# Vector engine order in the two attention phases: softmax row-sum chains interleaved with the low-half fills of the transposed probabilities

A Trainium2 kernel in raw Bass, reviewed for correctness before it was run.

## The reference

~~~python
import math
import jax
import jax.numpy as jnp
from jax import lax
import numpy as np
D_MODEL = 1024
BATCH = 1
SEQ = 1024
DEPTH = 1
GRID_W = 64
CTX_LEN = 256
MLA_HEADS = 8
MLA_NOPE = 64
MLA_ROPE = 32
MLA_QK = MLA_NOPE + MLA_ROPE
MLA_V = 64
Q_LORA = 256
KV_LORA = 128
SWA_HEADS = 8
SWA_KV_HEADS = 2
SWA_GROUP = SWA_HEADS // SWA_KV_HEADS
SWA_HD = 64
WINDOW = 128
BLOCK = 128
MIX_W = MLA_HEADS * MLA_V + SWA_HEADS * SWA_HD
IN_SIZES = (Q_LORA, KV_LORA, MLA_ROPE, SWA_HEADS * SWA_HD, SWA_KV_HEADS * SWA_HD, SWA_KV_HEADS * SWA_HD)
IN_W = Q_LORA + KV_LORA + MLA_ROPE + SWA_HEADS * SWA_HD + 2 * SWA_KV_HEADS * SWA_HD
D_FF = 4 * D_MODEL
ROPE_THETA = 10000.0
EPS = 1e-6
NEG_INF = -1e30
MLA_SCALE = 1.0 / math.sqrt(MLA_QK)
SWA_SCALE = 1.0 / math.sqrt(SWA_HD)
kernel_name = "hybrid_mla_swa_dit_block"
def rmsnorm(x, g):
    xf = x.astype(jnp.float32)
    y = xf * lax.rsqrt(jnp.mean(xf * xf, axis=-1, keepdims=True) + EPS)
    return (y * g.astype(jnp.float32)).astype(x.dtype)
def modulation(cond, w_mod, b_mod):
    m = jax.nn.silu(cond) @ w_mod + b_mod
    return jnp.split(m, 6, axis=-1)
def modulate(x, g, shift, scale):
    return rmsnorm(x, g) * (1.0 + scale) + shift
def axial_rope(rows, rot_dim):
    n_freq = rot_dim // 4
    inv = ROPE_THETA ** (-jnp.arange(n_freq, dtype=jnp.float32) / n_freq)
    row = jnp.repeat(jnp.arange(rows, dtype=jnp.float32), GRID_W)
    col = jnp.tile(jnp.arange(GRID_W, dtype=jnp.float32), rows)
    ang = jnp.concatenate([row[:, None] * inv, col[:, None] * inv], axis=-1)
    return jnp.cos(ang), jnp.sin(ang)
def apply_rope(x, cos, sin):
    half = x.shape[-1] // 2
    x1, x2 = x[..., :half], x[..., half:]
    c = cos[None, :, None, :].astype(x.dtype)
    s = sin[None, :, None, :].astype(x.dtype)
    return jnp.concatenate([x1 * c - x2 * s, x2 * c + x1 * s], axis=-1)
def project(h, w_in, g_q_a, w_uq, g_kv_a, w_ukv, g_mla_q, g_mla_k, g_swa_q, g_swa_k, rope):
    B, n, _ = h.shape
    z = h @ w_in
    offs = []
    acc = 0
    for sz in IN_SIZES[:-1]:
        acc += sz
        offs.append(acc)
    cq, ckv, kr, qs, ks, vs = jnp.split(z, offs, axis=-1)
    q_m = (rmsnorm(cq, g_q_a) @ w_uq).reshape(B, n, MLA_HEADS, MLA_QK)
    q_m = rmsnorm(q_m, g_mla_q)
    kv = (rmsnorm(ckv, g_kv_a) @ w_ukv).reshape(B, n, MLA_HEADS, MLA_NOPE + MLA_V)
    k_nope, v_m = kv[..., :MLA_NOPE], kv[..., MLA_NOPE:]
    k_rope = jnp.broadcast_to(kr[:, :, None, :], (B, n, MLA_HEADS, MLA_ROPE))
    k_m = rmsnorm(jnp.concatenate([k_nope, k_rope], axis=-1), g_mla_k)
    q_s = rmsnorm(qs.reshape(B, n, SWA_HEADS, SWA_HD), g_swa_q)
    k_s = rmsnorm(ks.reshape(B, n, SWA_KV_HEADS, SWA_HD), g_swa_k)
    v_s = vs.reshape(B, n, SWA_KV_HEADS, SWA_HD)
    if rope is not None:
        (cos_m, sin_m), (cos_s, sin_s) = rope
        q_m = jnp.concatenate([q_m[..., :MLA_NOPE], apply_rope(q_m[..., MLA_NOPE:], cos_m, sin_m)], axis=-1)
        k_m = jnp.concatenate([k_m[..., :MLA_NOPE], apply_rope(k_m[..., MLA_NOPE:], cos_m, sin_m)], axis=-1)
        q_s = apply_rope(q_s, cos_s, sin_s)
        k_s = apply_rope(k_s, cos_s, sin_s)
    return q_m, k_m, v_m, q_s, k_s, v_s
def mla_latent(q, k_lat, v_lat, k_ctx, v_ctx):
    B, S = q.shape[0], q.shape[1]
    nb = S // BLOCK
    k_all = jnp.concatenate([k_ctx, k_lat], axis=1)
    v_all = jnp.concatenate([v_ctx, v_lat], axis=1)
    qb = q.reshape(B, nb, BLOCK, MLA_HEADS, MLA_QK).transpose(1, 0, 2, 3, 4)
    def one_block(qblk):
        s = jnp.einsum('bqhd,bkhd->bhqk', qblk, k_all, preferred_element_type=jnp.float32) * MLA_SCALE
        p = jax.nn.softmax(s, axis=-1).astype(v_all.dtype)
        return jnp.einsum('bhqk,bkhd->bqhd', p, v_all)
    out = lax.map(one_block, qb)
    return out.transpose(1, 0, 2, 3, 4).reshape(B, S, MLA_HEADS * MLA_V)
def mla_context(q, k, v):
    B, n = q.shape[0], q.shape[1]
    s = jnp.einsum('bqhd,bkhd->bhqk', q, k, preferred_element_type=jnp.float32) * MLA_SCALE
    p = jax.nn.softmax(s, axis=-1).astype(v.dtype)
    return jnp.einsum('bhqk,bkhd->bqhd', p, v).reshape(B, n, MLA_HEADS * MLA_V)
def swa_latent(q, k, v, k_ctx, v_ctx, sink):
    B, S = q.shape[0], q.shape[1]
    nb = S // BLOCK
    n_ctx = k_ctx.shape[1]
    qb = q.reshape(B, nb, BLOCK, SWA_KV_HEADS, SWA_GROUP, SWA_HD)
    pad = ((0, 0), (BLOCK, BLOCK), (0, 0), (0, 0))
    kp = jnp.pad(k, pad).reshape(B, nb + 2, BLOCK, SWA_KV_HEADS, SWA_HD)
    vp = jnp.pad(v, pad).reshape(B, nb + 2, BLOCK, SWA_KV_HEADS, SWA_HD)
    kband = jnp.concatenate([kp[:, :-2], kp[:, 1:-1], kp[:, 2:]], axis=2)
    vband = jnp.concatenate([vp[:, :-2], vp[:, 1:-1], vp[:, 2:]], axis=2)
    blk = jnp.arange(nb)[:, None] * BLOCK
    qpos = blk + jnp.arange(BLOCK)[None, :]
    kpos = blk - BLOCK + jnp.arange(3 * BLOCK)[None, :]
    valid = ((jnp.abs(qpos[:, :, None] - kpos[:, None, :]) <= WINDOW)
             & (kpos[:, None, :] >= 0) & (kpos[:, None, :] < S))
    s_band = jnp.einsum('bnqhgd,bnkhd->bnhgqk', qb, kband, preferred_element_type=jnp.float32) * SWA_SCALE
    s_band = jnp.where(valid[None, :, None, None], s_band, NEG_INF)
    s_ctx = jnp.einsum('bnqhgd,bkhd->bnhgqk', qb, k_ctx, preferred_element_type=jnp.float32) * SWA_SCALE
    s_sink = jnp.broadcast_to(
        sink.astype(jnp.float32).reshape(SWA_KV_HEADS, SWA_GROUP)[None, None, :, :, None, None],
        s_band.shape[:-1] + (1,))
    p = jax.nn.softmax(jnp.concatenate([s_band, s_ctx, s_sink], axis=-1), axis=-1)
    p_band = p[..., :3 * BLOCK].astype(v.dtype)
    p_ctx = p[..., 3 * BLOCK:3 * BLOCK + n_ctx].astype(v.dtype)
    out = (jnp.einsum('bnhgqk,bnkhd->bnqhgd', p_band, vband)
           + jnp.einsum('bnhgqk,bkhd->bnqhgd', p_ctx, v_ctx))
    return out.reshape(B, S, SWA_HEADS * SWA_HD)
def swa_context(q, k, v, sink):
    B, n = q.shape[0], q.shape[1]
    qg = q.reshape(B, n, SWA_KV_HEADS, SWA_GROUP, SWA_HD)
    s = jnp.einsum('bqhgd,bkhd->bhgqk', qg, k, preferred_element_type=jnp.float32) * SWA_SCALE
    s_sink = jnp.broadcast_to(
        sink.astype(jnp.float32).reshape(SWA_KV_HEADS, SWA_GROUP)[None, :, :, None, None],
        s.shape[:-1] + (1,))
    p = jax.nn.softmax(jnp.concatenate([s, s_sink], axis=-1), axis=-1)[..., :n].astype(v.dtype)
    return jnp.einsum('bhgqk,bkhd->bqhgd', p, v).reshape(B, n, SWA_HEADS * SWA_HD)
def squared_relu_mlp(h, w1, w2):
    a = jax.nn.relu(h @ w1)
    return (a * a) @ w2
def setup_inputs(seed: int = 0) -> dict:
    key = jax.random.key(seed)
    ks = jax.random.split(key, 24)
    f32 = jnp.float32
    def w(k, shape, fan_in):
        return jax.random.normal(k, shape, f32) * (fan_in ** -0.5)
    def gain(k, shape):
        return 1.0 + 0.1 * jax.random.normal(k, shape, f32)
    L = DEPTH
    return {
        "x": jax.random.normal(ks[0], (BATCH, SEQ, D_MODEL), f32),
        "c": jax.random.normal(ks[1], (BATCH, D_MODEL), f32),
        "ctx": jax.random.normal(ks[2], (BATCH, CTX_LEN, D_MODEL), f32),
        "c_ctx": jax.random.normal(ks[3], (D_MODEL,), f32),
        "w_mod": w(ks[4], (L, D_MODEL, 6 * D_MODEL), D_MODEL),
        "b_mod": 0.01 * jax.random.normal(ks[5], (L, 6 * D_MODEL), f32),
        "g_attn": gain(ks[6], (L, D_MODEL)),
        "w_in": w(ks[7], (L, D_MODEL, IN_W), D_MODEL),
        "g_q_a": gain(ks[8], (L, Q_LORA)),
        "w_uq": w(ks[9], (L, Q_LORA, MLA_HEADS * MLA_QK), Q_LORA),
        "g_kv_a": gain(ks[10], (L, KV_LORA)),
        "w_ukv": w(ks[11], (L, KV_LORA, MLA_HEADS * (MLA_NOPE + MLA_V)), KV_LORA),
        "g_mla_q": gain(ks[12], (L, MLA_QK)),
        "g_mla_k": gain(ks[13], (L, MLA_QK)),
        "g_swa_q": gain(ks[14], (L, SWA_HD)),
        "g_swa_k": gain(ks[15], (L, SWA_HD)),
        "swa_sink": 0.5 * jax.random.normal(ks[16], (L, SWA_HEADS), f32),
        "w_out": w(ks[17], (L, MIX_W, D_MODEL), MIX_W),
        "g_mlp": gain(ks[18], (L, D_MODEL)),
        "w_mlp1": w(ks[19], (L, D_MODEL, D_FF), D_MODEL),
        "w_mlp2": w(ks[20], (L, D_FF, D_MODEL), D_FF),
    }
def reference(x, c, ctx, c_ctx, w_mod, b_mod, g_attn, w_in, g_q_a, w_uq, g_kv_a, w_ukv,
              g_mla_q, g_mla_k, g_swa_q, g_swa_k, swa_sink, w_out, g_mlp, w_mlp1, w_mlp2):
    rows = x.shape[1] // GRID_W
    rope = (axial_rope(rows, MLA_ROPE), axial_rope(rows, SWA_HD))
    for i in range(DEPTH):
        sh1, sc1, g1, sh2, sc2, g2 = [m[:, None, :] for m in modulation(c, w_mod[i], b_mod[i])]
        csh1, csc1, cg1, csh2, csc2, cg2 = modulation(c_ctx, w_mod[i], b_mod[i])
        h_lat = modulate(x, g_attn[i], sh1, sc1)
        h_ctx = modulate(ctx, g_attn[i], csh1, csc1)
        proj_args = (w_in[i], g_q_a[i], w_uq[i], g_kv_a[i], w_ukv[i],
                     g_mla_q[i], g_mla_k[i], g_swa_q[i], g_swa_k[i])
        qm_l, km_l, vm_l, qs_l, ks_l, vs_l = project(h_lat, *proj_args, rope)
        qm_c, km_c, vm_c, qs_c, ks_c, vs_c = project(h_ctx, *proj_args, None)
        mix_lat = jnp.concatenate([
            mla_latent(qm_l, km_l, vm_l, km_c, vm_c),
            swa_latent(qs_l, ks_l, vs_l, ks_c, vs_c, swa_sink[i]),
        ], axis=-1)
        x = x + g1 * (mix_lat @ w_out[i])
        x = x + g2 * squared_relu_mlp(modulate(x, g_mlp[i], sh2, sc2), w_mlp1[i], w_mlp2[i])
        if i + 1 < DEPTH:
            mix_ctx = jnp.concatenate([
                mla_context(qm_c, km_c, vm_c),
                swa_context(qs_c, ks_c, vs_c, swa_sink[i]),
            ], axis=-1)
            ctx = ctx + cg1 * (mix_ctx @ w_out[i])
            ctx = ctx + cg2 * squared_relu_mlp(modulate(ctx, g_mlp[i], csh2, csc2), w_mlp1[i], w_mlp2[i])
    return x
_drawn_inputs = setup_inputs
def setup_inputs(seed=0):
    import zlib
    import numpy as np
    out = dict(_drawn_inputs(seed))
    spreads = {}
    factors = {'b_mod': 3.18,
     'g_attn': 5.921,
     'g_q_a': 8.0,
     'g_mla_q': 8.0,
     'g_mla_k': 8.0,
     'g_swa_q': 8.0,
     'g_swa_k': 8.0,
     'swa_sink': 8.0}
    for name, (base, spread) in spreads.items():
        noise = np.random.default_rng([zlib.crc32(name.encode()), seed]).standard_normal(out[name].shape)
        drawn = base * np.exp(spread * noise) if base else spread * noise
        out[name] = jnp.asarray(drawn.astype(out[name].dtype))
    for name, factor in factors.items():
        out[name] = (out[name] * factor).astype(out[name].dtype)
    return out
~~~

## The kernel before

This version passed the check below.

Parts that the change does not touch are left out, as marked.

~~~python
from contextlib import ExitStack
import concourse.bass as bass
from concourse import mybir
F32 = mybir.dt.float32
F32R = mybir.dt.float32r
ALU = mybir.AluOpType
ACT = mybir.ActivationFunctionType
AX = mybir.AxisListType
P = 128
BANK = 512
D = 1024
KC = D // P
SEQ = 1024
CTX = 256
NT = (SEQ + CTX) // P
NCT = CTX // P
NB = SEQ // P
HEADS = 8
NOPE, ROPE, QK, VD = 64, 32, 96, 64
QL, KVL = 256, 128
SH, SKV, SD = 8, 2, 64
IN_W = QL + KVL + ROPE + SH * SD + 2 * SKV * SD
FF = 4096
NF = FF // P
KALL = SEQ + CTX
EPS = 1e-6
MLA_SCALE = QK ** -0.5
SWA_SCALE = SD ** -0.5
NS = SH + SKV
ZCH = ((0, 416), (416, 928), (928, 1184))
SPILLS = 7
UNITK = 5
GRP = SH // SKV
class Chain:
    def __init__(self, eng, sem):
        self.eng, self.sem, self.n, self.base = eng, sem, 0, 0
    def __call__(self, ins):
        self.n += 1
        ins.then_inc(self.sem, 1)
        self.eng.wait_ge(self.sem, self.base + self.n)
    def enter(self, turn, per):
        self.start, self.per = self.base + self.n, per
        self.base, self.n = self.start + turn * per, 0
    def leave(self, turns):
        assert self.n == self.per, ("instructions per turn", self.n)
        self.base, self.n = self.start + turns * self.per, 0
def bc(ap, n):
    return ap.unsqueeze(len(ap.shape)).to_broadcast(tuple(ap.shape) + (n,))
def mid(ap, n):
    return ap.unsqueeze(1).to_broadcast((ap.shape[0], n, ap.shape[1]))
def flat(ap):
    return ap.rearrange("p a b -> p (a b)")
def modulation_phase(nc, A, scr, w_in, w_uq, w_kv):
    NW = 6 * D
    WR = 3
    with ExitStack() as ctx:
        sb = lambda n, s, d=F32: ctx.enter_context(nc.sbuf_tensor(n, s, d))
        sem = lambda n: ctx.enter_context(nc.semaphore(n))
        wm = sb("m_w", [P, WR, NW])
        cc = sb("m_c", [P, KC, 2])
        ex = sb("m_e", [P, KC, 2])
        sT = sb("m_s", [P, KC, 32])
        bm = sb("m_b", [P, 3, BANK])
        mo = sb("m_o", [P, 3, BANK])
        ps = ctx.enter_context(nc.psum_tensor("m_ps", [P, 3, BANK], F32))
        c_loaded = sem("m_c_loaded")
        b_loaded = sem("m_b_loaded")
        w_loaded = [sem(f"m_w_loaded{i}") for i in range(WR)]
        cleared = sem("m_cleared")
        exped = sem("m_exped")
# ... lines 71 to 75 left out
        PR = 3
# ... lines 77 to 119 left out
        def _(dve):
            link = Chain(dve, chain)
            dve.wait_ge(exped, 1)
            link(nc.vector.tensor_scalar_add(flat(ex[:, :, :]), flat(ex[:, :, :]), 1.0))
            link(nc.vector.reciprocal(flat(ex[:, :, :]), flat(ex[:, :, :])))
            dve.wait_ge(cleared, 1)
            nc.vector.tensor_tensor(sT[:, :, 0:2], cc[:, :, :], ex[:, :, :], ALU.mult).then_inc(silu_ready, 1)
# ... lines 127 to 130 left out
            dve.wait_ge(b_loaded, 128)
            nc.vector.tensor_tensor(flat(mo[:, :, :]), flat(ps[:, :, :]), flat(bm[:, :, :]), ALU.add).then_inc(summed, 1)
        @block.tensor
        def _(pe):
# ... lines 135 to 142 left out
def token_phase(nc, A, scr):
    with ExitStack() as ctx:
        sb = lambda n, s, d=F32: ctx.enter_context(nc.sbuf_tensor(n, s, d))
        sem = lambda n: ctx.enter_context(nc.semaphore(n))
# ... lines 147 to 195 left out
        ps = ctx.enter_context(nc.psum_tensor("t_ps", [P, 8, BANK], F32))
        TB, UB = 3, 5
# ... lines 198 to 249 left out
        def _(sp):
# ... lines 251 to 254 left out
            def load_tab(t, b):
                sp.dma_start(tab[:, b, :], A["rope"][bass.ds(t * P, P), :]).then_inc(tab_loaded[b], 16)
            def step(t, b, load=True):
                if load and not (isinstance(t, int) and t > NT - 3):
# ... lines 259 to 343 left out
        def _(act):
# ... lines 345 to 350 left out
            def hi_fills(t):
                for k in range(3, 10):
# ... lines 353 to 364 left out
                    else:
                        ins = nc.scalar.activation(flat(sK[:, 0, :, :]), src[:, 0:SKV * P], ACT.Copy)
                    ins.then_inc(hi_ready, 1)
            def high_x(t):
                act.wait_ge(hv_ready, t + 1)
# ... lines 370 to 438 left out
        def _(dve):
            V = nc.vector
            link = Chain(dve, v_chain)
            def x_norm(e, t, b):
                dve.wait_ge(squared, e + 1)
                V.tensor_scalar(stx[:, :], stx[:, :], 1.0 / D, EPS, ALU.mult, ALU.add).then_inc(var_ready, 1)
                dve.wait_ge(root_ready, e + 1)
                link(V.reciprocal(stx[:, :], stx[:, :]))
                if not (isinstance(t, int) and t == 0):
                    dve.wait_ge(h_ready, t)
                V.tensor_scalar(flat(xn[:, :, :]), xt[:, b, :], stx[:, 0:1], None, ALU.mult).then_inc(xn_ready, 1)
            def modulate(t, fill0, cond, banks):
                for f in range(2):
# ... lines 452 to 455 left out
                dve.wait_ge(emptied, fill0 + 2)
                V.tensor_tensor(xn[:, :, :], xn[:, :, :], bc(mcol[:, 0, cond, :], P), ALU.add).then_inc(hv_ready, 1)
                dve.wait_ge(h_hi, t + 1)
                V.tensor_tensor(flat(hT[1][:, :, :]), flat(xn[:, :, :]), flat(hT[0][:, :, :]).bitcast(F32),
                                ALU.subtract).then_inc(h_ready, 1)
            def lo_fills(t):
                for k in range(3, 10):
# ... lines 463 to 475 left out
                    else:
                        ins = V.tensor_tensor(flat(sK[:, 1, :, :]), src[:, 0:SKV * P], flat(sK[:, 0, :, :]).bitcast(F32),
                                              ALU.subtract)
                    ins.then_inc(emptied, 1)
            def c_norm(e, b):
                zs = zs2[:, b, :]
                dve.wait_ge(squared, e + 1)
                V.tensor_scalar(stc[:, 0:1], stc[:, 0:1], 1.0 / QL, EPS, ALU.mult, ALU.add)
                V.tensor_scalar(stc[:, 1:2], stc[:, 1:2], 1.0 / KVL, EPS, ALU.mult, ALU.add).then_inc(var_ready, 1)
                dve.wait_ge(root_ready, e + 1)
                link(V.reciprocal(stc[:, :], stc[:, :]))
# ... lines 487 to 490 left out
            def step(t, b):
# ... lines 492 to 504 left out
                V.tensor_scalar(stn[:, 0:16], stn[:, 0:16], 1.0 / QK, EPS, ALU.mult, ALU.add)
                V.tensor_scalar(stn[:, 16:26], stn[:, 16:26], 1.0 / SD, EPS, ALU.mult, ALU.add).then_inc(var_ready, 1)
                if not (isinstance(t, int) and t >= NT - 2):
                    x_norm(EV(t, 1), t + 2, b)
# ... lines 509 to 531 left out
                for r in range(2):
                    ins = V.tensor_tensor(sn[:, SH + r::2, :], ros[:, SH:NS, :], bc(stn[:, 24:26], SD), ALU.mult)
                ins.then_inc(normed, 1)
                if not last:
                    c_norm(EV(t, 2), 1 - b)
# ... lines 537 to 555 left out
        def _(pe):
            MM = nc.tensor.matmul
# ... lines 558 to 576 left out
            def project(t, heads_of):
                pe.wait_ge(h_ready, t + 1)
                for j, (lo, hi) in enumerate(ZCH):
                    if not (isinstance(t, int) and t == 0):
                        pe.wait_ge(z_copied, t * 3 + j - 2)
                    for k in range(KC):
# ... lines 583 to 585 left out
                        if j == 0 and k < 7 and heads_of is not None:
                            fill_heads(heads_of, k + 3)
                    ins.then_inc(z_ready, 1)
            def step(t, b):
                first = isinstance(t, int) and t == 0
# ... lines 591 to 597 left out
                for j in range(4):
# ... lines 599 to 608 left out
                    else:
                        for i, (a, w) in enumerate(((0, 0), (0, 1), (1, 0))):
                            ins = MM(ps[:, UB + bank, :], cT[a][:, 2, :], w_kv[w][:, (j - 2) * BANK:(j - 1) * BANK],
                                     start=(i == 0), stop=(i == 2))
                    ins.then_inc(u_ready, 1)
                if not last:
                    project(t + 1, None if first else t)
# ... lines 616 to 632 left out
def swa_phase(nc, A, scr, mix, rs):
    with ExitStack() as ctx:
        sb = lambda n, s, d=F32: ctx.enter_context(nc.sbuf_tensor(n, s, d))
        sem = lambda n: ctx.enter_context(nc.semaphore(n))
        NKEY = UNITK * P
        UPI = 2 * SKV
# ... lines 639 to 652 left out
        ps = ctx.enter_context(nc.psum_tensor("s_ps", [P, 8, BANK], F32))
        TB, OB = 3, 6
# ... lines 655 to 666 left out
        out_low = sem("s_out_low")
        out_done = sem("s_out_done")
        v_chain = sem("s_v_chain")
        block = ctx.enter_context(nc.Block())
        NU = SKV * NB
        def tile_at(hh, kt):
            return P * (kt if hh == 1 else (kt + 3 if kt < 2 else kt - 2))
        FILLS = (((0, 0, 4, 0),), ((1, 0, 4, 0),), ((0, 4, 1, 0), (1, 4, 1, P)))
        @block.sync
        def _(sp):
            def load(j, u, n, wait=True):
                kv, blk, b = u // 2, j * 2 + u % 2, u
                if wait:
                    sp.wait_ge(out_ready, n - UPI + 1)
                col = blk * P
                sp.dma_start(qs[:, b, :].bitcast(F32), scr["sq"][bass.ds(blk + NCT, 1), :, kv * GRP * P:(kv + 1) * GRP * P]
                             .rearrange("a p c -> p (a c)")).then_inc(loaded[b], 16)
                sp.dma_start(kb[:, b, :, 0:CTX].bitcast(F32),
                             scr["sk"][kv, :, :, 0:CTX].rearrange("i p c -> p i c")).then_inc(loaded[b], 16)
                sp.dma_start(kb[:, b, :, CTX:NKEY].bitcast(F32),
                             scr["sk"][kv, :, :, bass.ds(col + CTX, 3 * P)].rearrange("i p c -> p i c")).then_inc(loaded[b], 16)
                sp.dma_start(vb[:, b, 0:NCT, :].bitcast(F32),
                             scr["sv"][0:NCT, :, kv * P:(kv + 1) * P].rearrange("a p c -> p a c")).then_inc(loaded[b], 16)
                sp.dma_start(vb[:, b, NCT:UNITK, :].bitcast(F32),
                             scr["sv"][bass.ds(blk + NCT, 3), :, kv * P:(kv + 1) * P].rearrange("a p c -> p a c")).then_inc(loaded[b], 16)
                if u < 2:
                    if wait:
                        sp.wait_ge(masked, n * 4 - 4)
                    sp.dma_start(mask[:, u, CTX:CTX + 3 * P],
                                 A["mask"][bass.ds(blk, 1)].rearrange("a p c -> p (a c)")).then_inc(mask_loaded[u], 16)
            sp.dma_start(ident[:, :], A["ident"]).then_inc(consts, 16)
            sp.dma_start(sink[:, :], A["swa_sink"].partition_broadcast(P).rearrange("p a n -> p (a n)")).then_inc(consts, 16)
# ... lines 699 to 709 left out
        def _(act):
            def hi_fill(s, k, kind):
# ... lines 712 to 714 left out
                for hh, kt0, nk, at in FILLS[k]:
                    ins = nc.scalar.activation(pT[0][:, ub, kt0:kt0 + nk, 2 * pair + hh, :],
                                               ps[:, TB + k, at:at + nk * P].rearrange("p (k c) -> p k c", k=nk), ACT.Copy)
                ins.then_inc(hi_ready, 1)
            def out_low_copy(n, b):
                act.wait_ge(out_ready, n + 1)
                nc.scalar.activation(ot[:, b, :], ps[SD:P, OB + b, :], ACT.Copy).then_inc(out_low, 1)
            def step(s, kind, head=True, tail=True, lag=True):
                if tail:
# ... lines 724 to 727 left out
                if head:
                    act.wait_ge(shift_ready, s + 1)
                    nb, ds, se, sm = (x[:, kind % 2, :] for x in (nb2, ds2, se2, sm2))
                    nc.scalar.activation(se, ds, ACT.Exp)
                    for hh in range(2):
                        ins = nc.scalar.activation(pr[:, kind % 2, hh, :], pr[:, kind % 2, hh, :], ACT.Exp, bias=nb[:, hh:hh + 1],
                                                   accum_out=sm[:, hh:hh + 1])
                    ins.then_inc(exped, 1)
            def s_half(s, kind):
                return base_unit[0] + (kind - 1) // 2
            base_unit = [0]
            act.wait_ge(cleared, 4)
            SPI = 2 * UPI
            for kind in range(SPI):
                s = kind
                step(s, kind, tail=s > 0, lag=(s - 1) // 2 >= 2)
                if s >= 3 and s % 2 == 1:
                    out_low_copy((s - 3) // 2, ((s - 3) // 2) % 2)
            with act.Fori(1, NB // 2) as j:
                base_unit[0] = j * UPI
                for kind in range(SPI):
                    step(j * SPI + kind, kind)
                    if kind % 2 == 1:
                        out_low_copy(j * UPI + (kind - 3) // 2, ((kind - 3) // 2) % 2)
            S = 2 * NU
            step(S, 0, head=False)
            out_low_copy(NU - 1, 1)
        @block.vector
        def _(dve):
            V = nc.vector
            link = Chain(dve, v_chain)
            def out(n, b, kv, blk):
                dve.wait_ge(out_low, n + 1)
                for r in range(2):
                    c0 = 4 + 2 * kv
                    V_ = V.tensor_tensor(mix[SD * r:SD * r + SD, c0:c0 + 2, bass.ds(blk * P, P)],
                                         ps[0:SD, OB + b, :].rearrange("p (g r c) -> p r g c", r=2, c=P)[:, r, :, :],
                                         ot[:, b, :].rearrange("p (g r c) -> p r g c", r=2, c=P)[:, r, :, :], ALU.add)
                V_.then_inc(out_done, 1)
            def lo_fill(s, k, kind):
                n = s * 3 + k
                pair, ub = kind % 2, (kind // 2) % 2
                dve.wait_ge(hi_ready, n + 1)
                for hh, kt0, nk, at in FILLS[k]:
                    ins = V.tensor_tensor(pT[1][:, ub, kt0:kt0 + nk, 2 * pair + hh, :],
                                          ps[:, TB + k, at:at + nk * P].rearrange("p (k c) -> p k c", k=nk),
                                          pT[0][:, ub, kt0:kt0 + nk, 2 * pair + hh, :].bitcast(F32), ALU.subtract)
                ins.then_inc(emptied, 1)
            def head(s, kind, blk, j):
                kv, pair, b = (kind // 4) % 2, kind % 2, (kind // 2) % 2
                h0 = kv * GRP + 2 * pair
                mx, nb, ds = (x[:, pair, :] for x in (mx2, nb2, ds2))
                if kv == 0 and pair == 0:
                    dve.wait_ge(mask_loaded[b], j * 16 + 16)
                dve.wait_ge(scored, s * 2 + 2)
                V.tensor_scalar(nb[:, :], sink[:, h0:h0 + 2], -1.0, None, ALU.mult)
                for hh in range(2):
                    m = mask[:, b, CTX:] if hh == 0 else mask[:, b, 0:NKEY]
                    src = ps[:, 0:3, :].rearrange("p a b -> p (a b)")[:, P + hh * NKEY:P + (hh + 1) * NKEY]
                    ins = V.tensor_tensor_reduce(out=pr[:, pair, hh, :], in0=src, in1=m, scale=1.0, scalar=sink[:, h0 + hh:h0 + hh + 1],
                                                 op0=ALU.add, op1=ALU.max, accum_out=mx[:, hh:hh + 1])
                ins.then_inc(masked, 2)
                dve.wait_ge(masked, s * 2 + 2)
                V.tensor_scalar(nb[:, :], mx[:, :], -1.0, None, ALU.mult)
                V.tensor_tensor(ds[:, :], sink[:, h0:h0 + 2], mx[:, :], ALU.subtract).then_inc(shift_ready, 1)
            def sums(s, kind, blk):
                kv, pair = (kind // 4) % 2, kind % 2
                h0 = kv * GRP + 2 * pair
                se, sm = (x[:, pair, :] for x in (se2, sm2))
                dve.wait_ge(exped, s + 1)
                link(V.tensor_tensor(sm[:, :], sm[:, :], se[:, :], ALU.add))
                link(V.reciprocal(sm[:, :], sm[:, :]))
                link(V.tensor_scalar(rs[:, bass.ds(blk, 1), HEADS + h0:HEADS + h0 + 2].rearrange("p a b -> p (a b)"),
                                     sm[:, :], 1.0, None, ALU.mult))
            def body(j, s0, kinds, first):
                for kind in kinds:
                    s, blk = s0 + kind, j * 2 + (kind // 2) % 2
                    if kind == 0:
                        pkind, pblk, pj = 7, j * 2 - 1, j
                    else:
                        pkind, pblk = kind - 1, j * 2 + ((kind - 1) // 2) % 2
                    has_prev = not (first and kind == 0)
                    head(s, kind, blk, j)
                    if has_prev:
                        sums(s - 1, pkind, pblk)
                        for k in range(3):
                            lo_fill(s - 1, k, pkind)
                    if kind % 2 == 1 and not (first and kind < 3):
                        un = (kind - 3) // 2
                        if un >= 0:
                            out(s0 // 2 + un if isinstance(s0, int) else j * UPI + un, un % 2, un // 2, j * 2 + un % 2)
                        else:
                            out(j * UPI - 1, 1, 1, j * 2 - 1)
            dve.wait_ge(consts, 32)
            dve.wait_ge(cleared, 4)
            SPI = 2 * UPI
            body(0, 0, range(SPI), True)
            with dve.Fori(1, NB // 2) as j:
                link.enter(j - 1, 3 * SPI)
                body(j, j * SPI, range(SPI), False)
                link.leave(NB // 2 - 1)
            S, last = 2 * NU, NB // 2
            sums(S - 1, 7, NB - 1)
            for k in range(3):
                lo_fill(S - 1, k, 7)
            out(NU - 1, 1, 1, NB - 1)
        @block.tensor
        def _(pe):
            def scores(s, kind, n, turn, wait):
                b, pair = kind // 2, kind % 2
                flat_ps = ps[:, 0:3, :].rearrange("p a b -> p (a b)")
                if pair == 0:
                    pe.wait_ge(loaded[b], turn * 80 + 80)
                if wait:
                    pe.wait_ge(masked, s * 2)
                for hh in range(2):
                    q = qs[:, b, (2 * pair + hh) * P:(2 * pair + hh + 1) * P]
                    base = P + hh * NKEY
                    ctx_at, band_at = (base + 3 * P, base) if hh == 0 else (base, base + CTX)
                    for at, lo, hi in ((band_at, CTX, NKEY), (ctx_at, 0, CTX)):
                        for i in range(2):
                            ins = nc.tensor.matmul(flat_ps[:, at:at + hi - lo], q, kb[:, b, i, lo:hi],
                                                   start=(i == 0), stop=(i == 1))
                    ins.then_inc(scored, 1)
            def transposes(s, kind, wait):
                pe.wait_ge(exped, s + 1)
                for k in range(3):
                    if wait:
                        pe.wait_ge(emptied, s * 3 + k - 2)
                    for hh, kt0, nk, at in FILLS[k]:
                        for kt in range(kt0, kt0 + nk):
                            c = tile_at(hh, kt)
                            last = nc.tensor.transpose(ps[:, TB + k, at + (kt - kt0) * P:at + (kt - kt0 + 1) * P],
                                                       pr[:, kind % 2, hh, c:c + P], ident[:, :])
                    last.then_inc(filled, 1)
            def values(n, ub, uv, s_end, wait):
                pe.wait_ge(emptied, s_end)
                if wait:
                    pe.wait_ge(out_done, n - 1)
                for kt in range(UNITK):
                    for i in range(2):
                        last = nc.tensor.matmul(ps[:, OB + ub, :], vb[:, uv, kt, :], pT[i][:, ub, kt, :, :].rearrange("p g c -> p (g c)"),
                                                start=(kt == 0 and i == 0), stop=(kt == UNITK - 1 and i == 1))
                last.then_inc(out_ready, 1)
            SPI = 2 * UPI
            def body(j, s0, turn0, first):
                for kind in range(SPI):
                    s = s0 + kind
                    turn = turn0
                    scores(s, kind, None, turn, not (first and kind == 0))
                    if not (first and kind == 0):
                        transposes(s - 1, (kind - 1) % SPI, not (first and kind == 1))
                    if kind % 2 == 1 and not (first and kind == 1):
                        un = (kind - 3) // 2
# ... lines 882 to 885 left out
            with pe.Fori(1, NB // 2) as j:
                body(j, j * SPI, j, False)
            S = 2 * NU
            transposes(S - 1, 7, True)
            values(NU - 1, 1, UPI - 1, NU * 6, True)
def mla_phase(nc, A, scr, mix, rs):
    with ExitStack() as ctx:
        sb = lambda n, s, d=F32: ctx.enter_context(nc.sbuf_tensor(n, s, d))
        sem = lambda n: ctx.enter_context(nc.semaphore(n))
# ... lines 895 to 899 left out
        pT = [sb(f"l_pT{i}", [P, 2, NT, 2, P], F32R) for i in range(2)]
        ot = sb("l_ot", [VD, 2 * P])
        nb = sb("l_nb", [P, 2])
        sm = sb("l_sm", [P, 4])
        inv = sb("l_inv", [P, 2])
        ps = ctx.enter_context(nc.psum_tensor("l_ps", [P, 8, BANK], F32))
        fps = ps[:, 0:5, :].rearrange("p a b -> p (a b)")
        TB, OB = 5, 7
# ... lines 908 to 917 left out
        out_low = sem("l_out_low")
        out_done = sem("l_out_done")
        v_chain = sem("l_v_chain")
        block = ctx.enter_context(nc.Block())
        TILES = ((0, 4), (4, 8), (8, 10))
        SPI = 2 * NB
        TURNS = HEADS // 2
        S = HEADS * NB
# ... lines 926 to 942 left out
        def _(pe):
# ... lines 944 to 970 left out
            def values(u, ukind, half, wait):
                b, ub = (ukind // 4) % 2, ukind % 2
                if half == 0:
                    pe.wait_ge(emptied, u * 6 + 6)
                    if wait:
                        pe.wait_ge(out_done, u)
                for t in range(NT):
                    last = nc.tensor.matmul(ps[:, OB, 0:2 * P], vb[:, b, t, :],
                                            pT[half][:, ub, t, :, :].rearrange("p q c -> p (q c)"),
                                            start=(half == 0 and t == 0), stop=(half == 1 and t == NT - 1))
                if half == 1:
                    last.then_inc(out_ready, 1)
            def turn(j, s0, u0, first):
                for kind in range(SPI):
                    s = s0 + kind
                    scores(s, kind, j, not (first and kind < 2))
                    prev = (kind - 1) % SPI
                    if not (first and kind == 0):
                        for k in range(2):
                            fill(s - 1, prev, k, not (first and kind == 1))
                    if not (first and kind < 3):
                        uk = (kind - 3) // 2
                        half = 0 if kind % 2 == 1 else 1
                        values(u0 + uk, uk % 8, half, not (first and uk == 0))
                    if not (first and kind == 0):
                        fill(s - 1, prev, 2, True)
            pe.wait_ge(consts, 16)
            turn(0, 0, 0, True)
            with pe.Fori(1, TURNS) as j:
                turn(j, j * SPI, j * 8, False)
            for k in range(2):
                fill(S - 1, SPI - 1, k, True)
            values(S // 2 - 2, 6, 1, True)
            fill(S - 1, SPI - 1, 2, True)
            values(S // 2 - 1, 7, 0, True)
            values(S // 2 - 1, 7, 1, True)
        @block.scalar
        def _(act):
# ... lines 1009 to 1016 left out
            def turn(s0, u0, first):
                for kind in range(SPI):
                    s = s0 + kind
                    prev = (kind - 1) % SPI
                    if not (first and kind == 0):
                        if prev % 2 == 0 and not (first and kind < 5):
                            act.wait_ge(out_ready, u0 + (kind - 1) // 2 - 1)
                        for k in range(2):
                            hi_fill(s - 1, prev, k)
                    act.wait_ge(shift_ready, s + 1)
                    odd, at = kind % 2, (kind % 2) * KALL
                    parts = ((0, 256), (256, KALL)) if odd else ((1024, KALL), (0, 1024))
                    for (lo, hi), c, done in zip(parts, (odd, 2 + odd), (shared_read, exped)):
                        nc.scalar.activation(pr[:, odd, lo:hi], fps[:, at + lo:at + hi], ACT.Exp,
                                             bias=nb[:, odd:odd + 1], accum_out=sm[:, c:c + 1]).then_inc(done, 1)
                    if not (first and kind == 0):
                        hi_fill(s - 1, prev, 2)
                    if kind % 2 == 0 and not (first and kind < 4):
                        low(u0 + (kind - 4) // 2)
            def low(u):
                act.wait_ge(out_ready, u + 1)
                nc.scalar.activation(ot[:, :], ps[VD:P, OB, 0:2 * P], ACT.Copy).then_inc(out_low, 1)
            turn(0, 0, True)
            with act.Fori(1, TURNS) as j:
                turn(j * SPI, j * 8, False)
            for k in range(3):
                hi_fill(S - 1, SPI - 1, k)
            low(S // 2 - 2)
            low(S // 2 - 1)
        @block.vector
        def _(dve):
            V = nc.vector
            link = Chain(dve, v_chain)
            def lo_fill(s, kind, k):
                n_par = (kind * 3 + k) % 2
                ub, q2 = (kind // 2) % 2, kind % 2
                lo, hi = TILES[k]
                dve.wait_ge(hi_ready, s * 3 + k + 1)
                V.tensor_tensor(pT[1][:, ub, lo:hi, q2, :],
                                ps[:, TB + n_par, 0:(hi - lo) * P].rearrange("p (t c) -> p t c", c=P),
                                pT[0][:, ub, lo:hi, q2, :].bitcast(F32), ALU.subtract).then_inc(emptied, 1)
            def out(u, h, uk):
                r, q0 = (uk // 4) % 2, (uk % 4) * 2 * P
                dve.wait_ge(out_low, u + 1)
                V.tensor_tensor(mix[VD * r:VD * r + VD, bass.ds(h, 1), q0:q0 + 2 * P].rearrange("p a c -> p (a c)"),
                                ps[0:VD, OB, 0:2 * P], ot[:, :], ALU.add).then_inc(out_done, 1)
            def total(s, kind, j):
                dve.wait_ge(exped, s + 1)
                c = kind % 2
                link(V.tensor_tensor(inv[:, c:c + 1], sm[:, c:c + 1], sm[:, 2 + c:3 + c], ALU.add))
                link(V.reciprocal(inv[:, c:c + 1], inv[:, c:c + 1]))
                V.tensor_scalar(rs[:, kind % NB, bass.ds(j * 2 + kind // NB, 1)], inv[:, c:c + 1], 1.0, None, ALU.mult)
            def turn(j, s0, u0, first):
                for kind in range(SPI):
                    s = s0 + kind
                    prev = (kind - 1) % SPI
                    pj = j - 1 if kind == 0 else j
                    dve.wait_ge(scored, s + 1)
                    V.tensor_reduce(nb[:, kind % 2:kind % 2 + 1], fps[:, (kind % 2) * KALL:(kind % 2 + 1) * KALL],
                                    AX.X, ALU.max, negate=True).then_inc(shift_ready, 1)
                    if not (first and kind == 0):
                        for k in range(2):
                            lo_fill(s - 1, prev, k)
                        total(s - 1, prev, pj)
                        lo_fill(s - 1, prev, 2)
                    if kind % 2 == 0 and not (first and kind < 4):
                        uk = (kind - 4) // 2
                        out(u0 + uk, j - 1 if uk < 0 else j, uk % 8)
            turn(0, 0, 0, True)
            with dve.Fori(1, TURNS) as j:
                link.enter(j - 1, 2 * SPI)
                turn(j, j * SPI, j * 8, False)
                link.leave(TURNS - 1)
            total(S - 1, SPI - 1, TURNS - 1)
            for k in range(3):
                lo_fill(S - 1, SPI - 1, k)
            out(S // 2 - 2, TURNS - 1, 6)
            out(S // 2 - 1, TURNS - 1, 7)
def out_phase(nc, A, scr, mix, rs, h2):
    with ExitStack() as ctx:
        sb = lambda n, s, d=F32: ctx.enter_context(nc.sbuf_tensor(n, s, d))
        sem = lambda n: ctx.enter_context(nc.semaphore(n))
        WR = 4
        w_out = [sb(f"o_w{i}", [P, KC, D], F32R) for i in range(2)]
        raw = sb("o_raw", [P, WR, D])
        ident = sb("o_ident", [P, P])
        g1 = sb("o_g1", [P, D])
        mcol = sb("o_mcol", [P, 2, KC])
        gcol = sb("o_gcol", [P, KC])
        rb = sb("o_rb", [P, HEADS + SH, VD])
        mn = sb("o_mn", [P, KC, P])
        mT = h2
        xt = sb("o_x", [P, D])
        x1 = sb("o_x1", [P, D])
        xn = sb("o_xn", [P, KC, P])
        st = sb("o_st", [P, 1])
        ps = ctx.enter_context(nc.psum_tensor("o_ps", [P, 8, BANK], F32))
        BB, TB = 0, 4
        YB = (2, 6)
        consts = sem("o_consts")
        w_loaded = [sem(f"o_w_loaded{i}") for i in range(WR)]
        w_hi = sem("o_w_hi")
        w_lo = sem("o_w_lo")
        x_loaded = sem("o_x_loaded")
        widened = sem("o_widened")
        spread = sem("o_spread")
# ... lines 1123 to 1166 left out
        def _(pool):
            for t in range(NB):
                if t:
                    pool.wait_ge(spread, 2 * t)
                nc.gpsimd.tensor_copy(rb[:, :, :], bc(rs[:, t, :], VD)).then_inc(widened, 1)
        @block.scalar
        def _(act):
# ... lines 1174 to 1195 left out
        def _(dve):
            V = nc.vector
# ... lines 1198 to 1203 left out
            def scale_mix(t):
                if t:
                    dve.wait_ge(m_ready, t)
                for f in range(2):
                    dve.wait_ge(spread, 2 * t + f + 1)
                    V.tensor_tensor(mn[:, 4 * f:4 * f + 4, :], ps[:, BB + f, :].rearrange("p (k c) -> p k c", k=4),
                                    mix[:, 4 * f:4 * f + 4, t * P:(t + 1) * P], ALU.mult).then_inc(scaled, 1)
            def low_mix(t):
                dve.wait_ge(m_hi, t + 1)
# ... lines 1213 to 1223 left out
            for t in range(NB):
# ... lines 1225 to 1229 left out
                dve.wait_ge(x_loaded, 16 * t + 16)
                V.tensor_tensor(x1[:, :], x1[:, :], xt[:, :], ALU.add).then_inc(x1_ready, 1)
                dve.wait_ge(squared, t + 1)
                V.tensor_scalar(st[:, :], st[:, :], 1.0 / D, EPS, ALU.mult, ALU.add).then_inc(var_ready, 1)
                dve.wait_ge(root_ready, t + 1)
                link(V.reciprocal(st[:, :], st[:, :]))
                V.tensor_scalar(flat(xn[:, :, :]), x1[:, :], st[:, 0:1], None, ALU.mult).then_inc(xn_ready, 1)
                if t + 2 < NB:
                    scale_mix(t + 2)
# ... lines 1239 to 1243 left out
                dve.wait_ge(scaled_h, 2 * t + 2)
                V.tensor_tensor(xn[:, :, :], xn[:, :, :], bc(mcol[:, 0, :], P), ALU.add).then_inc(hv_ready, 1)
                dve.wait_ge(h_hi, t + 1)
                V.tensor_tensor(h2[1][:, :, t * P:(t + 1) * P], xn[:, :, :], h2[0][:, :, t * P:(t + 1) * P].bitcast(F32),
# ... lines 1248 to 1288 left out
def mlp_phase(nc, A, scr, h2, out):
    with ExitStack() as ctx:
        sb = lambda n, s, d=F32: ctx.enter_context(nc.sbuf_tensor(n, s, d))
        sem = lambda n: ctx.enter_context(nc.semaphore(n))
        FC = 4
        NCH = NF // FC
# ... lines 1295 to 1304 left out
        ps = ctx.enter_context(nc.psum_tensor("f_ps", [P, 8, BANK], F32))
# ... lines 1306 to 1326 left out
        def _(sp):
            def load_w1(g, wait=True):
                if wait:
                    sp.wait_ge(w1_ready, g)
                sp.dma_start(w1r[:, :, :], w1_dram[bass.ds(g, 1)].rearrange("f p k c -> p (f k) c")).then_inc(w1_loaded, 16)
            def load_w2(g, wait=True):
                if wait:
                    sp.wait_ge(w2_ready, g)
                sp.dma_start(w2r[:, :], w2_dram[bass.ds(g, 1)].rearrange("f p n -> p (f n)")).then_inc(w2_loaded, 16)
            load_w1(0, wait=False)
            load_w2(0, wait=False)
# ... lines 1338 to 1379 left out
        def _(dve):
            V = nc.vector
# ... lines 1382 to 1385 left out
            def turn(ch, g0, first, last):
# ... lines 1387 to 1399 left out
                for t in range(NB):
# ... lines 1401 to 1406 left out
                    dve.wait_ge(gated, n + 1)
                    V.tensor_tensor(acc[:, t, :], acc[:, t, :], tmp[:, :], ALU.add).then_inc(added, 1)
            w1_low(0, 0)
            dve.wait_ge(consts, 16)
# ... lines 1411 to 1451 left out
def layer(nc, A, out):
    scratch = lambda n, s: nc.dram_tensor(f"scratch_{n}", s, F32, kind="Internal").ap()
# ... lines 1454 to 1464 left out
    with ExitStack() as ctx:
        h2 = [ctx.enter_context(nc.sbuf_tensor(f"h2_{i}", [P, KC, SEQ], F32R)) for i in range(2)]
        with ExitStack() as inner:
            mix = inner.enter_context(nc.sbuf_tensor("mix", [P, KC, SEQ], F32))
            rs = inner.enter_context(nc.sbuf_tensor("rs", [P, NB, HEADS + SH], F32))
# ... lines 1470 to 1473 left out
INS = ["x", "c", "ctx", "c_ctx", "w_mod", "b_mod", "g_attn", "w_in", "g_q_a", "w_uq", "g_kv_a", "w_ukv", "g_mla_q",
# ... lines 1475 to 1494 left out
def kernel(**inputs):
# ... lines 1496 to 1502 left out
    A = {n: nc.dram_tensor(f"in_{n}", v.shape, mybir.dt.from_np(v.dtype), kind="ExternalInput").ap() for n, v in host.items()}
    out = nc.dram_tensor("out_0", (1, SEQ, D), F32, kind="ExternalOutput").ap()
# ... lines 1505 to 1508 left out
~~~

## The change

The short dependent chains that turn softmax sums into reciprocals made the Vector engine wait after every small instruction. `Chain` gains `mark` and `reach`, so an instruction can be counted now and waited for later. In `swa_phase` and `mla_phase` each of the three `lo_fill` subtractions is placed behind one link of the chain, so useful work covers the link's latency. Arithmetic, buffers and cross-engine semaphores stay the same.

~~~diff
--- before.py
+++ after.py
@@ -36,8 +36,13 @@
         self.eng, self.sem, self.n, self.base = eng, sem, 0, 0
     def __call__(self, ins):
         self.n += 1
         ins.then_inc(self.sem, 1)
+        self.eng.wait_ge(self.sem, self.base + self.n)
+    def mark(self, ins):
+        self.n += 1
+        ins.then_inc(self.sem, 1)
+    def reach(self):
         self.eng.wait_ge(self.sem, self.base + self.n)
     def enter(self, turn, per):
         self.start, self.per = self.base + self.n, per
         self.base, self.n = self.start + turn * per, 0
@@ -759,12 +764,12 @@
             def out(n, b, kv, blk):
                 dve.wait_ge(out_low, n + 1)
                 for r in range(2):
                     c0 = 4 + 2 * kv
-                    V_ = V.tensor_tensor(mix[SD * r:SD * r + SD, c0:c0 + 2, bass.ds(blk * P, P)],
-                                         ps[0:SD, OB + b, :].rearrange("p (g r c) -> p r g c", r=2, c=P)[:, r, :, :],
-                                         ot[:, b, :].rearrange("p (g r c) -> p r g c", r=2, c=P)[:, r, :, :], ALU.add)
-                V_.then_inc(out_done, 1)
+                    ins = V.tensor_tensor(mix[SD * r:SD * r + SD, c0:c0 + 2, bass.ds(blk * P, P)],
+                                          ps[0:SD, OB + b, :].rearrange("p (g r c) -> p r g c", r=2, c=P)[:, r, :, :],
+                                          ot[:, b, :].rearrange("p (g r c) -> p r g c", r=2, c=P)[:, r, :, :], ALU.add)
+                ins.then_inc(out_done, 1)
             def lo_fill(s, k, kind):
                 n = s * 3 + k
                 pair, ub = kind % 2, (kind // 2) % 2
                 dve.wait_ge(hi_ready, n + 1)
@@ -789,17 +794,23 @@
                 ins.then_inc(masked, 2)
                 dve.wait_ge(masked, s * 2 + 2)
                 V.tensor_scalar(nb[:, :], mx[:, :], -1.0, None, ALU.mult)
                 V.tensor_tensor(ds[:, :], sink[:, h0:h0 + 2], mx[:, :], ALU.subtract).then_inc(shift_ready, 1)
-            def sums(s, kind, blk):
+            def sums_and_low(s, kind, blk):
                 kv, pair = (kind // 4) % 2, kind % 2
                 h0 = kv * GRP + 2 * pair
                 se, sm = (x[:, pair, :] for x in (se2, sm2))
                 dve.wait_ge(exped, s + 1)
-                link(V.tensor_tensor(sm[:, :], sm[:, :], se[:, :], ALU.add))
-                link(V.reciprocal(sm[:, :], sm[:, :]))
-                link(V.tensor_scalar(rs[:, bass.ds(blk, 1), HEADS + h0:HEADS + h0 + 2].rearrange("p a b -> p (a b)"),
-                                     sm[:, :], 1.0, None, ALU.mult))
+                link.mark(V.tensor_tensor(sm, sm, se, ALU.add))
+                lo_fill(s, 0, kind)
+                link.reach()
+                link.mark(V.reciprocal(sm, sm))
+                lo_fill(s, 1, kind)
+                link.reach()
+                link.mark(V.tensor_scalar(rs[:, bass.ds(blk, 1), HEADS + h0:HEADS + h0 + 2].rearrange("p a b -> p (a b)"),
+                                          sm, 1.0, None, ALU.mult))
+                lo_fill(s, 2, kind)
+                link.reach()
             def body(j, s0, kinds, first):
                 for kind in kinds:
                     s, blk = s0 + kind, j * 2 + (kind // 2) % 2
                     if kind == 0:
@@ -808,11 +819,9 @@
                         pkind, pblk = kind - 1, j * 2 + ((kind - 1) // 2) % 2
                     has_prev = not (first and kind == 0)
                     head(s, kind, blk, j)
                     if has_prev:
-                        sums(s - 1, pkind, pblk)
-                        for k in range(3):
-                            lo_fill(s - 1, k, pkind)
+                        sums_and_low(s - 1, pkind, pblk)
                     if kind % 2 == 1 and not (first and kind < 3):
                         un = (kind - 3) // 2
                         if un >= 0:
                             out(s0 // 2 + un if isinstance(s0, int) else j * UPI + un, un % 2, un // 2, j * 2 + un % 2)
@@ -826,11 +835,9 @@
                 link.enter(j - 1, 3 * SPI)
                 body(j, j * SPI, range(SPI), False)
                 link.leave(NB // 2 - 1)
             S, last = 2 * NU, NB // 2
-            sums(S - 1, 7, NB - 1)
-            for k in range(3):
-                lo_fill(S - 1, k, 7)
+            sums_and_low(S - 1, 7, NB - 1)
             out(NU - 1, 1, 1, NB - 1)
         @block.tensor
         def _(pe):
             def scores(s, kind, n, turn, wait):
@@ -1059,14 +1066,19 @@
                 r, q0 = (uk // 4) % 2, (uk % 4) * 2 * P
                 dve.wait_ge(out_low, u + 1)
                 V.tensor_tensor(mix[VD * r:VD * r + VD, bass.ds(h, 1), q0:q0 + 2 * P].rearrange("p a c -> p (a c)"),
                                 ps[0:VD, OB, 0:2 * P], ot[:, :], ALU.add).then_inc(out_done, 1)
-            def total(s, kind, j):
+            def total_and_low(s, kind, j):
                 dve.wait_ge(exped, s + 1)
                 c = kind % 2
-                link(V.tensor_tensor(inv[:, c:c + 1], sm[:, c:c + 1], sm[:, 2 + c:3 + c], ALU.add))
-                link(V.reciprocal(inv[:, c:c + 1], inv[:, c:c + 1]))
+                link.mark(V.tensor_tensor(inv[:, c:c + 1], sm[:, c:c + 1], sm[:, 2 + c:3 + c], ALU.add))
+                lo_fill(s, kind, 0)
+                link.reach()
+                link.mark(V.reciprocal(inv[:, c:c + 1], inv[:, c:c + 1]))
+                lo_fill(s, kind, 1)
+                link.reach()
                 V.tensor_scalar(rs[:, kind % NB, bass.ds(j * 2 + kind // NB, 1)], inv[:, c:c + 1], 1.0, None, ALU.mult)
+                lo_fill(s, kind, 2)
             def turn(j, s0, u0, first):
                 for kind in range(SPI):
                     s = s0 + kind
                     prev = (kind - 1) % SPI
@@ -1074,23 +1086,18 @@
                     dve.wait_ge(scored, s + 1)
                     V.tensor_reduce(nb[:, kind % 2:kind % 2 + 1], fps[:, (kind % 2) * KALL:(kind % 2 + 1) * KALL],
                                     AX.X, ALU.max, negate=True).then_inc(shift_ready, 1)
                     if not (first and kind == 0):
-                        for k in range(2):
-                            lo_fill(s - 1, prev, k)
-                        total(s - 1, prev, pj)
-                        lo_fill(s - 1, prev, 2)
+                        total_and_low(s - 1, prev, pj)
                     if kind % 2 == 0 and not (first and kind < 4):
                         uk = (kind - 4) // 2
                         out(u0 + uk, j - 1 if uk < 0 else j, uk % 8)
             turn(0, 0, 0, True)
             with dve.Fori(1, TURNS) as j:
                 link.enter(j - 1, 2 * SPI)
                 turn(j, j * SPI, j * 8, False)
                 link.leave(TURNS - 1)
-            total(S - 1, SPI - 1, TURNS - 1)
-            for k in range(3):
-                lo_fill(S - 1, SPI - 1, k)
+            total_and_low(S - 1, SPI - 1, TURNS - 1)
             out(S // 2 - 2, TURNS - 1, 6)
             out(S // 2 - 1, TURNS - 1, 7)
 def out_phase(nc, A, scr, mix, rs, h2):
     with ExitStack() as ctx:
~~~

## The check

The check is the build for the chip, then a run in the instruction-level simulator with its race detector on. The run must end, and the outputs must be finite and agree with the reference within bounds. The ways it can end:

A. it passes
B. a data race: two accesses to the same memory (SBUF, PSUM or DRAM) that nothing orders, a PSUM bank conflict among them
C. a semaphore race: a wait that different increments can meet, or an increment or clear that is not ordered with a wait and can change what the wait sees
D. deadlock or hang: instructions wait on each other for ever, whether the build finds the cycle, the simulator stops, or the run times out
E. NaN or inf turns up in an output or on the way
F. wrong values: finite, but they differ from the reference by more than the check allows
G. a read of memory that was never written or still holds another tile's data, or an access out of bounds
H. the build refuses the kernel: no space, an operand or instruction that the hardware rules do not allow, or a check of the builder such as low-precision accumulation
I. the chip stops the program with an error

## The review, before the run

**Chain dependencies (SWA).** The chain on `sm` is add, in-place reciprocal, then a scaled copy to `rs`. The Trainium skill's VectorE page says same-engine program order alone does not make a read after write safe, so each link needs its wait. `link.reach()` stands between the add and the reciprocal, and between the reciprocal and the copy. Each `reach` waits for `base + n`, and `n` counts exactly the marks issued. `lo_fill` touches only `ps[:, TB + k]`, `pT[0]` and `pT[1]`, so it may sit between the links.

**Chain dependencies (MLA).** `inv` is added, reached, inverted, reached and then read by the copy to `rs`. As before, the last copy carries no mark. `inv[:, c]` is rewritten two steps later by the same in-order engine, and other waits lie between.

**Chain counts, SWA.** SPI is 8. The peeled body makes 7 calls of 3 marks, so 21. The loop has 3 turns of 24, matching `link.enter(j - 1, 3 * SPI)`, which reaches 93. The tail adds 3, giving 96 = 32 steps × 3.

**Chain counts, MLA.** SPI is 16. The peeled turn makes 15 × 2 = 30. Three turns of 32 match `2 * SPI` and reach 126. The tail brings 128 = 64 × 2. The assertion in `leave` holds in both phases. Only the Vector engine raises or waits on each `v_chain`, and every mark is reached before the next, so no wait has two possible sources.

**The moved wait in MLA.** This is the place that deserves the least trust. `dve.wait_ge(exped, s + 1)` used to come after two fills in the loop and now precedes all three. For step s-1 it needs ACT's second Exp of that step. ACT issues that Exp after `shift_ready`, which the Vector engine has already raised for s-1. ACT's `hi_fill(s - 1, prev, 0)` follows that Exp in ACT's own order, so the old first wait on `hi_ready` already implied it. The third fill needs ACT to pass Exp(s), which needs `shift_ready` s+1; the reduce that raises it comes before `total_and_low`. No cycle appears. In SWA the cross-engine waits keep their old order.

**Reuse of `sm`, `se` and `nb`.** In SWA, ACT next writes the same pair at step s+2, after `shift_ready` from `head(s+2)`. The sums of step s run during step s+1, and the final `reach` finishes them before that head. In MLA, `sm[:, c]` and `sm[:, 2+c]` are read by the marked add, reached well before the reduce of s+2. ACT's concurrent Exp writes the columns of the other parity. `nb` is rewritten only after the `exped` wait of two steps earlier.

**pT and PSUM banks.** Each fill still waits on its own `hi_ready` value, `s * 3 + k + 1`, and raises `emptied` once, in k order. PE therefore sees the same `emptied` count at each transpose and at `values`. Fills keep their order against `out`, so `pT[1]` slots are rewritten under the same conditions. ACT's read and the Vector engine's read of one transpose bank remain ordered by `hi_ready`.

**Calls, shapes and names.** The SWA calls use `lo_fill(s, k, kind)` and the MLA calls use `lo_fill(s, kind, k)`, each matching its own definition. The tails pass kind 7 and `SPI - 1`, as before. Bare `sm` and `se` are the same [P, 2] access patterns as `sm[:, :]`. Renaming `V_` to `ins` in `out` still increments on the second instruction. No call to `sums` or `total` remains in the shown bodies.

**Numerics and initialisation.** Operands and operations are identical, only their order across independent buffers changes. Nothing is read before its old producer.

**End of phase.** The last unmarked MLA `rs` write is covered by the end of the Block, as it was before.

Chances: A 0.94, B 0.02, C 0.01, D 0.01, E 0.003, F 0.007, G 0.002, H 0.006, I 0.002.

Forecast: A

## The result

The version passed the check.

## Which parts matter

Each of these was run through the same check:

- the change without its part at lines 798 to 801 (from `link(V.tensor_tensor(sm[:, :], sm[:, :], se[:, :], ALU.add))`) of the kernel before: deadlocked ("DeadlockException: Deadlock detected! / simulate(): machine quiescent with 62 timeline(s) still parked — deadlock: /   core 0 I-2745: parked on SemWait { wait: SyncWait { sync_type: semaphore, id: 159, ant_name: Some("s_filled"), wait_mode: sem_ge_imm, wait_value: Some(4), wait_reg: None }, receive_overhead_ns: 8 }")

## Why

The change reorders Vector-engine work on buffers that do not overlap and keeps every semaphore count. The riskiest places follow.

**Links of the SWA chain.** `sm` is added in place, inverted in place, then copied to `rs`. The Trainium skill's page on VectorE says that issue order does not protect a same-engine read after write. The order comes from `link.reach()`, which waits for `base + n` after each marked instruction. What now lies between mark and reach is `lo_fill`, which touches only PSUM transpose banks and `pT`. Leaving out the `reach` before the reciprocal would have left its read of `sm` with no wait on the add (not run).

**Counts.** In SWA the peeled body makes 7 calls of 3 marks, 21 in all. Each of three loop turns makes 24, which `link.enter(j - 1, 3 * SPI)` expects, and the tail brings the total to 96. In MLA the counts are 30, then three turns of 32, then 2, for 128. Had the third MLA instruction been marked too, a turn would hold 48 against 32, and the assertion in `leave` would have stopped the build (not run).

**The moved wait in MLA.** `dve.wait_ge(exped, s + 1)` now stands before all three fills. In trip order, the Vector engine's reduce for step s raises `shift_ready` and only then calls `total_and_low(s - 1, prev, pj)`. Scalar's Exps of step s-1 stand directly behind the wait on the earlier `shift_ready`, and in Scalar's code the second of them precedes `hi_fill(s - 1, prev, 0)`. The old first wait on `hi_ready` therefore already lay behind that Exp. The third fill needs Scalar to get past Exp(s), whose `shift_ready` is already raised. Moving the call ahead of the reduce would have closed a cycle: the third fill would wait for an Exp whose shift comes later in the Vector engine's own code (not run).

**Reuse of the sums.** Scalar writes the same parity again two steps later, after a `shift_ready` raised by the head or reduce of that step. The last read of the old sums, the copy to `rs` in SWA and the add in MLA, was reached one trip earlier. The unmarked MLA copy to `rs` was unmarked before the change as well.

**Where the fills now live.** The call sites lost their `for k in range(3):` loops, so the body of `sums_and_low` is the only place that issues the SWA fills. The run without lines 798 to 801 shows this. With the old three links there, no SWA `lo_fill` is called, and in the lines of `swa_phase` shown nothing else raises its `emptied`.

On the Tensor engine, `transposes(0, ...)` runs without a wait on `emptied` and brings `filled` to 3. Then come `scores(2, ...)` and `transposes(1, ...)`, whose first wait on `emptied` is for 1×3+0−2 = 1. The transposes that would bring `filled` to 4 stand after that wait. The report names a wait on `s_filled` with value 4. That fits Scalar's `hi_fill` for step 1, k = 0, though the line with its wait is left out. The Vector engine, which should have raised `emptied`, goes on to `head` of step 3. There it waits for `scored` 8, and `scores(3, ...)` stands behind the parked transposes.

**What is not settled.** That run tests a half-applied change: it shows that the fills must be issued there once the call-site loops are gone, not that their interleaving or the `reach` calls are needed. No run tests the MLA hunk separately. Whether the order saves time is not shown. Several waits of Scalar and of the loaders lie in left-out lines; they did not change.

## On a chip

The skill's VectorE page reports stale same-engine reads measured on trn2 when no semaphore stands between two consecutive Vector instructions of which the second reads the first's result; in the two changed chains the code keeps a `reach` between each write and its dependent read, so that hazard is covered there. Whether covering the link latency with fills shortens the run on a chip rests on nothing shown.

## The review in hindsight

The forecast of a pass was right. The deciding step was the one on the moved wait: "ACT's `hi_fill(s - 1, prev, 0)` follows that Exp in ACT's own order, so the old first wait on `hi_ready` already implied it", together with the third fill checked against the reduce that precedes the call. The chain totals of 96 and 128, worked out for peeled body, loop and tail, closed the semaphore question.

The review also noted that each fill "raises `emptied` once, in k order". The run without the new SWA body shows what that increment carries: without it the phase stops at the second set of transposes. The review could have said outright that the removed call-site loops leave `sums_and_low` as the only issuer of those fills, but its conclusion did not depend on it. No real flaw was found.

## What to carry to other kernels

When work moves from a call site into a helper, check that it is issued exactly once: a half-applied move here left a semaphore unraised and deadlocked the phase. When independent work is placed between a producer and its wait, check that the wait still stands before the dependent read, because VectorE issue order alone does not protect it. Recount the increments per loop turn, peeled part and tail.
